# A change to a kernel

A Trainium2 kernel in raw Bass. Each change is traced through the code before it is run; then its result is given, and at the end why.

## The inputs

From the reference program:

~~~python
D_MODEL = 1024
BATCH = 1
SEQ = 512
DEPTH = 2
N_MIXERS = 2
N_HYENA = (DEPTH + 1) // 2
N_RWKV = DEPTH // 2
RMS_EPS = 1e-6
HY_ORDER = 2
HY_N_PROJ = HY_ORDER + 1
HY_SHORT_CONV = 3
HY_EMB = 33
HY_BANDS = (HY_EMB - 1) // 2
HY_FILTER_WIDTH = 64
HY_DECAY_TARGET = 1e-2
HY_FAST_DECAY_PCT = 0.3
HY_SLOW_DECAY_PCT = 1.5
RW_HEAD = 64
RW_HEADS = D_MODEL // RW_HEAD
RW_DECAY_LORA = 64
RW_ICLR_LORA = 64
RW_VRES_LORA = 32
RW_GATE_LORA = 128
RW_GN_EPS = RW_HEAD * 1e-5
RW_N_LERP = 6
D_FF = ((8 * D_MODEL // 3 + 255) // 256) * 256
FFN_CONV = 3
_first_inputs = first_inputs
_narrow_inputs = first_inputs
DEPTH_2 = 1
MLA_HEADS = 4
QK_NOPE_DIM = 64
QK_ROPE_DIM = 32
V_HEAD_DIM = 64
Q_RANK = D_MODEL // 4
KV_RANK = D_MODEL // 8
ROPE_BASE = 10000.0
Q_BLOCK = 128
SG_GROUPS = 4
SG_WIDTH = D_MODEL // 4
SG_CHUNK = 128
CONV_WIDTH = D_MODEL // 4
CONV_K = 3
POOL_WINDOWS = (2, 4, 8, 16)
POOL_WIDTH = D_MODEL // 4
POOL_GROUP = POOL_WIDTH // 4
N_BRANCH = 4
EPS = 1e-6
N_MOD = 6
def setup_inputs(seed=0):
    out = dict(first_inputs(seed))
    for name, value in second_inputs(seed + 1).items():
        if name != "x":
            out[name + "_2"] = value
    for name, value in third_inputs(seed + 2).items():
        if name != "x":
            out[name + "_3"] = value
    return out
def setup_inputs(seed=0):
    import zlib
    import numpy as np
    out = dict(_drawn_inputs(seed))
    spreads = {}
    factors = {'gate_b_2': 3.44,
     'b_dw_3': 5.614,
     'g_conv_ln_3': 3.853,
     'b_conv_ln_3': 3.636,
     'g_out_attn_3': 3.644,
     'g_out_conv_3': 3.742,
     'g_norm2_3': 2.696}
    for name, (base, spread) in spreads.items():
        noise = np.random.default_rng([zlib.crc32(name.encode()), seed]).standard_normal(out[name].shape)
        drawn = base * np.exp(spread * noise) if base else spread * noise
        out[name] = jnp.asarray(drawn.astype(out[name].dtype))
    for name, factor in factors.items():
        out[name] = (out[name] * factor).astype(out[name].dtype)
    return out
~~~

## The kernel

This version passes the check below. Parts that the changes do not touch are left out, as marked.

~~~python
from contextlib import ExitStack, nullcontext
import numpy as np
import concourse.bass as bass
from concourse import mybir
F32 = mybir.dt.float32
F32R = mybir.dt.float32r
I32 = mybir.dt.int32
ACT = mybir.ActivationFunctionType
ALU = mybir.AluOpType
AX = mybir.AxisListType
P = 128
S = 512
D = 1024
DT = D // P
# ... lines 15 to 50 left out
POFF, NPAR = {}, 0
# ... lines 52 to 93 left out
class Steps:
    def __init__(self, eng, sem):
        self.eng, self.sem, self.n = eng, sem, 0
    def go(self, ins):
        ins.then_inc(self.sem, 1)
        self.n += 1
    def carry(self):
        self.eng.sem_inc(self.sem, 1)
# ... lines 102 to 108 left out
    def tell(self, *sems):
        self.settle()
        for s in sems:
            self.eng.sem_inc(s, 1)
# ... lines 113 to 119 left out
        self.st, self.j, self.it, self.body = st, j, it, body
# ... lines 121 to 144 left out
def build(nc, d, out):
    ctx = ExitStack()
    with ctx:
        sems = {}
        def sem(name):
            if name not in sems:
                sems[name] = ctx.enter_context(nc.semaphore(name))
            return sems[name]
# ... lines 153 to 174 left out
        arena = sb("arena", [P, NT, S])
# ... lines 176 to 178 left out
        X = sb("X", [P, DT, S])
        with nc.sbuf_tensor("h_low", [P, DT, S], F32R) as h_low:
            pass
        H = sb("H", [P, DT, S])
        root = sb("root", [P, S])
        par = sb("par", [P, NPAR])
        cst = sb("cst", [P, NCST])
        gp = ctx.enter_context(nc.psum_tensor("gp", [P, BANKS, S], F32))
        aux = ctx.enter_context(nc.psum_tensor("aux", [P, BANKS, S], F32))
        def pcol(name, i=0):
            return par[:, bass.ds(POFF[name] + i, 1)]
# ... lines 190 to 197 left out
        x_ready = sem("x_ready")
# ... lines 199 to 201 left out
        sum_ready, stat_ready = sem("sum_ready"), sem("stat_ready")
        sq_ready, sq_folded = sem("sq_ready"), sem("sq_folded")
# ... lines 204 to 207 left out
        def slab_wait(pe, slab, it=None, per_it=0):
# ... lines 209 to 230 left out
        def split_act(act, slab, st, it=None, per_it=0):
# ... lines 232 to 262 left out
        def split_pe(pe, name, high, low, ksizes=None, before=None, body=8, beside=None, between=None, opening=0):
# ... lines 264 to 269 left out
            def passes(t, s, i, k):
# ... lines 271 to 273 left out
                for q, (wt, x) in enumerate(((w_high, high), (w_high, low), (w_low, high))):
# ... lines 275 to 289 left out
            for t in loop_tiles(pe, st, None, body):
# ... lines 291 to 296 left out
                for s, n in enumerate(kt):
# ... lines 298 to 307 left out
        def high_act(act, a, high, shift=None, keep=False):
            for k in range(DT):
                n_act.h += 1
                act.wait_ge(h_made, n_act.h)
                bias = None if shift is None else pcol("b_ada3", shift * DT + k)
                if keep:
                    a(nc.scalar.activation(H[:, k, :], H[:, k, :], ACT.Identity, bias=bias))
                if bias is None or keep:
                    nc.scalar.activation(high(k), H[:, k, :], ACT.Copy).then_inc(h_high, 1)
                else:
                    nc.scalar.activation(high(k), H[:, k, :], ACT.Identity, bias=bias).then_inc(h_high, 1)
        def split_h_dve(dve, v, high, low, make, shift=None):
            def lower(k):
                dve.wait_ge(h_high, n_dve.high + k + 1)
                if shift is None:
                    nc.vector.tensor_tensor(low(k), H[:, k, :], high(k).bitcast(F32), ALU.subtract).then_inc(h_ready, 1)
                else:
                    nc.vector.scalar_tensor_tensor(out=low(k), in0=H[:, k, :], scalar=pcol("b_ada3", shift * DT + k),
# ... lines 326 to 335 left out
        def split_norm_dve(dve, v, gain, parts, g0=0):
            n_dve.sums += 1
            n_dve.sq += DT
            dve.wait_ge(stat_ready, n_dve.sums)
            split_h_dve(dve, v, tiles_of(parts), tiles_of(parts, DT), lambda k: nc.vector.scalar_tensor_tensor(
                out=H[:, k, :], in0=X[:, k, :], scalar=pcol(gain, g0 + k), in1=root[:], op0=ALU.mult, op1=ALU.mult))
        def split_gain_act(k, gain, g0, high):
            nc.scalar.activation(high(k), X[:, k, :], ACT.Copy, scale=pcol(gain, g0 + k))
        def split_gain_dve(k, gain, g0, high, low):
            nc.vector.scalar_tensor_tensor(out=low(k), in0=X[:, k, :], scalar=pcol(gain, g0 + k),
                                           in1=high(k).bitcast(F32), op0=ALU.mult, op1=ALU.subtract).then_inc(h_ready, 1)
        def residual_gain_act(act, a, name, gain, g0, high, sq):
            base = n_act.x - DT
            def made(k):
                act.wait_ge(x_ready, base + k + 1)
                split_gain_act(k, gain, g0, high)
                nc.scalar.activation(sq(k), X[:, k, :], ACT.Square).then_inc(sq_ready, 1)
            n_act.x += DT
# ... lines 354 to 358 left out
        def residual_gain_dve(dve, v, name, bias, gain, g0, high, low, sq):
            def made(k):
                dve.wait_ge(sq_ready, n_dve.sq + k + 1)
                split_gain_dve(k, gain, g0, high, low)
                if k:
                    fold_dve(v, sq, k)
            for t in loop_tiles(dve, STAGE[name], v):
                consume_wait(dve, t)
                x = X[:, t.j, :]
                v.go(nc.vector.tensor_tensor(x, gp[:, t.bank, :], x, ALU.add) if bias is None else
                     nc.vector.scalar_tensor_tensor(out=x, in0=gp[:, t.bank, :], scalar=bias(t.j), in1=x,
                                                    op0=ALU.add, op1=ALU.add))
                v.tell(drained[t.bank], x_ready)
# ... lines 372 to 377 left out
        def inverse_root(act, a, scale, eps, bank=0, into=None):
            dst = root[:] if into is None else into
            n_act.sums += 1
            nc.scalar.preload_act_table_set("natural_log_exp_and_others")
            act.wait_ge(sum_ready, n_act.sums)
            a(nc.scalar.activation(dst, aux[:, bank, :], ACT.Ln, scale=scale, bias=const(eps) if eps else 0.0))
            nc.scalar.activation(dst, dst, ACT.Exp, scale=-0.5).then_inc(stat_ready, 1)
        def root_act(act, a):
            inverse_root(act, a, 1.0 / D, "eps")
        def root_dve(dve, v):
            n_dve.sums += 1
            n_dve.sq += DT
            dve.wait_ge(stat_ready, n_dve.sums)
# ... lines 391 to 394 left out
        def split_tile_dve(dve, v, src, high, low, done):
            v(nc.vector.tensor_copy(high, src))
            v.go(nc.vector.tensor_tensor(low, src, high, ALU.subtract))
# ... lines 398 to 403 left out
                eng.wait_ge(shared_done, st.shared0 + t.j + 1)
            else:
                eng.wait_ge(slab_done, st.slab0 + st.slabs)
        def shared_tile_done(t, last):
            if t.j < t.st.tiles - 1:
# ... lines 409 to 418 stand in the diff
                split_ahead_act(act, t)
            square(DT - 1)
        def norm_act(act, a, n, src, sq, src_wait, scale, eps="eps", root_wait=None, first=None):
            for k in range(n):
                if first and k == DT - 2:
                    split_first_act(act, first)
                src_wait(k)
                nc.scalar.activation(sq(k), src(k), ACT.Square).then_inc(sq_ready, 1)
            if root_wait:
                root_wait()
            inverse_root(act, a, scale, eps)
        def norm_pe(pe, n, sq):
            if n_pe.sums:
                pe.wait_ge(stat_ready, n_pe.sums)
            for k in range(n):
                n_pe.sq += 1
                pe.wait_ge(sq_ready, n_pe.sq)
                last = nc.tensor.matmul(aux[:, 0, :], ones, sq(k), start=(k == 0), stop=(k == n - 1))
            last.then_inc(sum_ready, 1)
            n_pe.sums += 1
        def folded_norm_pe(pe, sq, apart=True, added=None):
            if n_pe.sums:
                pe.wait_ge(stat_ready, n_pe.sums)
# ... lines 442 to 446 left out
            if apart:
                nc.tensor.matmul(aux[:, 0, :], ones, sq(DT - 2), start=added is None, stop=False)
                pe.wait_ge(sq_ready, n_pe.sq)
            nc.tensor.matmul(aux[:, 0, :], ones, sq(DT - 1), start=not apart, stop=True).then_inc(sum_ready, 1)
            n_pe.sums += 1
# ... lines 452 to 456 left out
        def folds_dve(dve, v, sq, n=DT - 1):
            for k in range(1, n):
                dve.wait_ge(sq_ready, n_dve.sq + k + 1)
                fold_dve(v, sq, k)
            v.tell(sq_folded)
        def norm_dve(dve, v, n, src, gain, dst, done):
            n_dve.sums += 1
            n_dve.sq += n
            dve.wait_ge(stat_ready, n_dve.sums)
            for k in range(n):
                nc.vector.scalar_tensor_tensor(out=dst(k), in0=src(k), scalar=gain(k), in1=root[:],
                                               op0=ALU.mult, op1=ALU.mult).then_inc(done, 1)
        n_pe, n_act, n_dve = Count(), Count(), Count()
        Xk, Hk = (lambda k: X[:, k, :]), (lambda k: H[:, k, :])
        def arena_tiles(base):
            return lambda k: arena[:, base + k, :]
        def x_wait(eng, count):
            base = count.x - DT
            def wait(k):
                if base >= 0:
                    eng.wait_ge(x_ready, base + k + 1)
# ... lines 478 to 480 left out
        def pre_norm_act(act, a, first=None):
            norm_act(act, a, DT, Xk, Hk, x_wait(act, n_act), 1.0 / D, first=first)
            n_act.x += DT
        def root_norm_act(act, a):
            norm_act(act, a, 0, None, None, None, 1.0 / D)
            n_act.x += DT
        def pre_norm_dve(dve, v, gain, g0=0):
            norm_dve(dve, v, DT, Xk, lambda k: pcol(gain, g0 + k), Hk, h_ready)
# ... lines 489 to 496 left out
        def residual_dve(dve, v, name, bias=None, body=8, sq=None, beside=None):
            st = STAGE[name]
            for t in loop_tiles(dve, st, v, body):
                consume_wait(dve, t)
                if bias is None:
                    ins = nc.vector.tensor_tensor(X[:, t.idx, :], gp[:, t.bank, :], X[:, t.idx, :], ALU.add)
                else:
                    ins = nc.vector.scalar_tensor_tensor(out=X[:, t.idx, :], in0=gp[:, t.bank, :],
                                                         scalar=bias(t.idx), in1=X[:, t.idx, :],
                                                         op0=ALU.add, op1=ALU.add)
                v.go(ins)
                v.tell(drained[t.bank], x_ready)
# ... lines 509 to 513 left out
        def copy_act(act, a, name, dst, func=ACT.Copy, bias=None, rows=P, done=None, body=8):
            st = STAGE[name]
            for t in loop_tiles(act, st, a, body):
# ... lines 517 to 519 left out
                kw = {} if bias is None else {"bias": bias(t.idx)}
# ... lines 521 to 563 left out
        def hyena_pe(pe):
            split_x = h_parts_before(pe)
            def beside(j):
                if j == 2:
                    pe.wait_ge(cst_in, 16)
                    folded_norm_pe(pe, arena_tiles(hX1), False)
# ... lines 570 to 604 left out
            pe.wait_ge(stat_ready, 1)
# ... lines 606 to 660 left out
        def hyena_act(act, a):
# ... lines 662 to 669 left out
            for k in range(DT):
                nc.scalar.activation(arena[:, hX1 + k, :], X[:, k, :], ACT.Square).then_inc(sq_ready, 1)
            n_act.x += DT
            split_first_act(act, "hy_in", 2)
            for t in loop_tiles(act, STAGE["hy_in"], a, body=24):
# ... lines 675 to 696 left out
                nc.scalar.activation(arena[:, hX1 + t.idx, :], z, ACT.Identity, scale=pcol("hy_conv_w", 24 + t.idx),
                                     bias=pcol("hy_conv_b", t.idx)).then_inc(hy_copied, 1)
# ... lines 699 to 847 left out
        ADA_GROUP = 4
        def ada_load(sp, i, it=None, per_it=0):
            if i >= 2:
                sp.wait_ge(ada_used, i - 1 if it is None else it * per_it + (i - 1))
            src = d["ada"][i] if it is None else d["ada"][i:][it * per_it]
            sp.dma_start(ADA_W[i % 2], src).then_inc(ada_in[i % 2], 16)
        def ada_dve(dve, v, i, it=None):
# ... lines 855 to 859 left out
            if i % ADA_GROUP == ADA_GROUP - 1:
                first = i - (ADA_GROUP - 1)
                sums = par[:, POFF["mod_sums3"]:POFF["mod_sums3"] + ADA_GROUP]
# ... lines 863 to 879 left out
        def ffn1_act(act, a, layer):
# ... lines 881 to 885 left out
            for t in loop_tiles(act, STAGE[f"up{layer}"], a):
                tmp, z = arena[:, ffT + t.j % 4, :], gp[:, t.bank, :]
                split_ahead_act(act, t)
                if t.it is None and t.j == 0:
                    root_act(act, a)
                    if layer:
                        act.wait_ge(ada_c, 16)
                        act.wait_ge(stat_ready, n_act.sums)
# ... lines 894 to 899 left out
                nc.scalar.activation(tmp, z, ACT.Identity, scale=ff_cols(layer, t, 1),
                                     bias=pcol("ff_conv_b", layer * 2 * F1T + t.idx)).then_inc(aff_ready, 1)
# ... lines 902 to 908 left out
            else:
                squares_beside_act(act, a, f"down{layer}", Xk, arena_tiles(ffX2), x_wait(act, n_act))
        def ffn1_dve(dve, v, layer):
            if layer == 0:
                dve.sem_inc(pair_done, 2)
# ... lines 914 to 1046 left out
        def rwkv_pe(pe):
# ... lines 1048 to 1050 left out
            for n, (w, out, slabs) in enumerate(((side[0], tiles[0], 0), (MU_W, tiles[1], 1), (side[1], tiles[2], 1),
# ... lines 1052 to 1056 left out
                for k in range(DT):
                    if n == 0 and k == 2:
                        folded_norm_pe(pe, arena_tiles(ffX2))
                    if n == 0:
                        pe.wait_ge(x_ready, DT + k + 1)
                    last = nc.tensor.matmul(dst, w[:, k, :], X[:, k, :], start=(k == 0), stop=(k == DT - 1))
                last.then_inc(lora_psum, 1)
                if slabs:
                    pe.wait_ge(lora_psum, F3 + n + 1)
                    pe.sem_inc(slab_done, slabs)
# ... lines 1067 to 1097 left out
            for name in ("rw_a2", "rw_w2"):
# ... lines 1099 to 1101 left out
                for t in loop_tiles(pe, st):
# ... lines 1103 to 1105 left out
                    src = arena[:, wTA, :] if name == "rw_a2" else root[half, :]
# ... lines 1107 to 1329 left out
        def rwkv_act(act, a):
# ... lines 1331 to 1358 left out
            for dst, src, func in ((root[:], RAW_W, ACT.Tanh), (RAW_G, RAW_G, ACT.Sigmoid)):
                nc.scalar.activation(dst, src, func).then_inc(lora_ready, 1)
# ... lines 1361 to 1384 left out
            def decays(nxt, d):
# ... lines 1386 to 1389 left out
                nc.scalar.activation(EX[d], EX[d], ACT.Exp, scale=-KAPPA).then_inc(rw_exp, 1)
# ... lines 1391 to 1427 left out
            def rates(p):
                if p == 2:
                    act.wait_ge(raw_copied, RAW)
                for x, bias in ((arena[:, wA + p, :], pcol("rw_a0", p)), (arena[:, wS + p, :], pcol("rw_w0", p)),
                                (arena[:, wS + DT + p, :], pcol("rw_w0", DT + p))):
                    nc.scalar.activation(x, x, ACT.Sigmoid, bias=bias).then_inc(rkv_ready, 1)
# ... lines 1434 to 1452 left out
            def deviations(i):
                act.wait_ge(rw_var, i + 1)
                nc.scalar.activation(NORMS[:, 32 * i:32 * i + 32], aux[:, 2 + i, 32 * i:32 * i + 32], ACT.Sqrt,
                                     scale=1.0 / HD, bias=const("gn_eps")).then_inc(rw_root2, 1)
# ... lines 1457 to 1469 left out
        def rwkv_pool(pool, g):
            cols = lambda name, at_, n: par[:, POFF[name] + at_:POFF[name] + at_ + DT].unsqueeze(2).broadcast_to((P, DT, n))
            gain = lambda n: cols("norm_mix", DT, n)
# ... lines 1473 to 1530 left out
        def rwkv_dve(dve, v):
# ... lines 1532 to 1742 left out
            def free(t):
                dve.wait_ge(yg_ready, t.j + 1)
                dve.sem_inc(drained[t.bank], 1)
# ... lines 1746 to 1784 left out
        def final_gain_act(act, a):
            base = n_act.x - DT
            def made(k):
                act.wait_ge(x_ready, base + k + 1)
                split_gain_act(k, "norm_mix_pre2", 0, tiles_of(bH))
                nc.scalar.activation(sq_x(k), X[:, k, :], ACT.Square).then_inc(sq_ready, 1)
                nc.scalar.activation(sq_g(k), X[:, k, :], ACT.Square, scale=pcol("final_norm", k)).then_inc(sq_ready, 1)
# ... lines 1792 to 1799 left out
        def final_gain_dve(dve, v, beside):
            def made(k):
                dve.wait_ge(sq_ready, n_dve.sq + 2 * k + 2)
# ... lines 1803 to 1806 left out
            for t in loop_tiles(dve, STAGE["down1"], v):
# ... lines 1808 to 1810 left out
                v.tell(drained[t.bank], x_ready)
# ... lines 1812 to 1825 left out
        def final_roots_act(act, a):
# ... lines 1827 to 1829 left out
            nc.scalar.activation(INV_1, LN_1, ACT.Exp, scale=-1.0).then_inc(final_ln, 1)
            nc.scalar.activation(ROOT_1, LN_1, ACT.Exp, scale=-0.5).then_inc(final_ln, 1)
            act.wait_ge(final_scaled, PAST + 2)
            nc.scalar.activation(LN_2, INV_1, ACT.Ln, scale=1.0 / D, bias=const("eps")).then_inc(final_ln, 1)
            act.wait_ge(final_scaled, PAST + 3)
            nc.scalar.activation(COMB, LN_2, ACT.Exp, scale=-0.5).then_inc(final_ln, 1)
# ... lines 1836 to 1844 left out
        def final_norm_dve(dve, v, lo, hi):
            for k in range(lo, hi):
                nc.vector.scalar_tensor_tensor(out=X[:, k, :], in0=X[:, k, :], scalar=pcol("final_norm", k), in1=ROOT_1,
                                               op0=ALU.mult, op1=ALU.mult).then_inc(x_ready, 1)
# ... lines 1849 to 1854 left out
        def sum_pe(pe, n, src):
            pe.wait_ge(stat_ready, n_pe.sums)
            for k in range(n):
                last = nc.tensor.matmul(aux[:, 0, :], ones, src(k), start=(k == 0), stop=(k == n - 1))
            last.then_inc(sum_ready, 1)
            n_pe.sums += 1
        def mean_act(act, width):
            n_act.sums += 1
            act.wait_ge(sum_ready, n_act.sums)
            nc.scalar.activation(root[:], aux[:, 0, :], ACT.Copy, scale=1.0 / width).then_inc(stat_ready, 1)
        def centre_dve(dve, v, n, src):
            n_dve.sums += 1
            dve.wait_ge(stat_ready, n_dve.sums)
# ... lines 1868 to 1870 left out
        def scale_shift_dve(dve, v, n, src, gain, bias, dst, done):
            n_dve.sums += 1
            n_dve.sq += n
            dve.wait_ge(stat_ready, n_dve.sums)
            for k in range(n):
                v(nc.vector.scalar_tensor_tensor(out=dst(k), in0=src(k), scalar=gain(k), in1=root[:],
                                                 op0=ALU.mult, op1=ALU.mult))
                nc.vector.tensor_scalar(dst(k), dst(k), bias(k), None, ALU.add).then_inc(done, 1)
# ... lines 1879 to 1949 left out
        def attention_dve(dve, v, A, beside=None):
            def maximum(i):
# ... lines 1952 to 1956 left out
                else:
                    nc.vector.tensor_scalar(stat(n, 1), stat(n, 0), u.root, -1.0, ALU.mult, ALU.mult).then_inc(at_max, 1)
# ... lines 1959 to 1970 left out
        relu_ready, f_ready, o_sum = sem("relu_ready"), sem("f_ready"), sem("o_sum")
# ... lines 1972 to 2039 left out
        def two_pool(pool, g):
# ... lines 2041 to 2046 left out
            def add(b, k):
                pool.wait_ge(merged, (1 + (b == 0)) * DT + k + 1)
                pool.wait_ge(weighed, SCANNED + (b == 0) * DT + k + 1)
                nc.gpsimd.tensor_tensor(H[:, k, :], H[:, k, :], arena[:, bG + b * DT + k, :], ALU.add).then_inc(merged, 1)
# ... lines 2051 to 2057 left out
        def two_pe(pe):
            def beside(j):
                if j == 2:
                    final_sums_pe(pe)
                if j == 6:
                    norm_pe(pe, 2, bsq)
                if j == 8:
                    norm_pe(pe, 1, arena_tiles(bOUT + 2))
                if j == 10:
                    pe.wait_ge(in2_ready, 8)
                    sum_pe(pe, 2, arena_tiles(bV))
                if j == 13:
                    norm_pe(pe, 2, arena_tiles(bOUT + 3))
# ... lines 2071 to 2079 left out
            def branch_tile(b, t, bank):
                made, st = (mla_out, sg_out, conv_out, pool_out)[b], STAGE[f"br2_{b}"]
                high, at_high, at_low = BRANCH[b]
                for k in range(2):
# ... lines 2084 to 2087 left out
                    for q, (wt, x) in enumerate(((w_high, high[:, at_high + k, :]), (w_high, br_low[:, at_low + k, :]),
# ... lines 2089 to 2136 left out
            pe.wait_ge(stat_ready, n_pe.sums)
# ... lines 2138 to 2161 left out
            folded_norm_pe(pe, arena_tiles(8))
            constants_pe(5)
            ffn2_pe(pe, 2, lambda j: folded_norm_pe(pe, arena_tiles(8), False) if j == 5 else None)
            folded_norm_pe(pe, arena_tiles(8), added=root[:])
            constants_pe(3)
        def post_norm_act(act, a, name, ready):
            for t in loop_tiles(act, STAGE[name], a):
# ... lines 2169 to 2172 left out
                nc.scalar.activation(arena[:, 8 + t.j, :], arena[:, t.j, :], ACT.Square).then_inc(sq_ready, 1)
            norm_act(act, a, 0, None, None, None, 1.0 / D)
        def post_gain_act(act, gain):
            base = n_act.x - DT
            for k in range(DT):
                act.wait_ge(x_ready, base + k + 1)
                nc.scalar.activation(fH[:, k, :], X[:, k, :], ACT.Copy, scale=pcol(gain, k)).then_inc(h_high, 1)
                nc.scalar.activation(arena[:, 8 + k, :], X[:, k, :], ACT.Square).then_inc(sq_ready, 1)
            n_act.x += DT
        def mean_error_act(act, a):
            n_act.sums += 1
            act.wait_ge(sum_ready, n_act.sums)
            a(nc.scalar.activation(root[:], aux[:, 0, :], ACT.Square, scale=1.0 / D, bias=const("eps")))
            nc.scalar.activation(root[:], root[:], ACT.Copy, scale=EPS * D / P).then_inc(stat_ready, 1)
        def post_norm_dve(dve, v, gain, after=None):
            n_dve.sums += 1
            n_dve.sq += DT
            dve.wait_ge(stat_ready, n_dve.sums)
            for k in range(DT):
                o = arena[:, k, :]
                v(nc.vector.scalar_tensor_tensor(out=o, in0=o, scalar=pcol(gain, k), in1=root[:],
                                                 op0=ALU.mult, op1=ALU.mult))
                nc.vector.tensor_tensor(X[:, k, :], X[:, k, :], o, ALU.add).then_inc(x_ready, 1)
                if after and k:
                    after(k - 1)
            if after:
                after(DT - 1)
            n_dve.x += DT
        def post_gain_dve(dve, v, gain):
            def lower(k):
                dve.wait_ge(h_high, n_dve.high + k + 1)
                split_gain_dve(k, gain, 0, tiles_of(fH), tiles_of(fH, DT))
            post_norm_dve(dve, v, "norm_mix_post2", lower)
            folds_dve(dve, v, arena_tiles(8), DT)
            n_dve.sums += 1
            n_dve.sq += DT
# ... lines 2209 to 2214 stand in the diff
                if t.j == 0:
                    final_roots_act(act, a)
                act.wait_ge(in2_scaled, PAST + t.j + 1)
                a.go(nc.scalar.activation(arena[:, t.j, :], gp[:, t.bank, :],
                                          ACT.Gelu_apprx_tanh if bU <= t.j < bCX else ACT.Copy))
                a.tell(drained[t.bank], in2_ready)
                if t.j == 2:
                    for k in range(3):
                        nc.scalar.activation(arena[:, bOUT + k, :], arena[:, bCQ + k, :], ACT.Square).then_inc(sq_ready, 1)
                if t.j == 6:
                    inverse_root(act, a, 1.0 / 256, "eps")
                if t.j == 8:
                    act.wait_ge(lat_ready, 2)
                    inverse_root(act, a, 1.0 / 128, "eps")
# ... lines 2229 to 2231 left out
                if t.j == 11:
                    act.wait_ge(ln_c, 1)
                    for k in range(2):
                        nc.scalar.activation(arena[:, bOUT + 3 + k, :], arena[:, bV + k, :], ACT.Square).then_inc(sq_ready, 1)
                if t.j == 13:
                    inverse_root(act, a, 1.0 / 256, "eps")
            def gates(name, first, free):
                for t in loop_tiles(act, STAGE[name], a, body=16):
# ... lines 2240 to 2243 left out
                    a.go(nc.scalar.activation(arena[:, bG + t.j, :], gp[:, t.bank, :], ACT.Sigmoid,
                                              bias=pcol("gate_b2", first + t.j)))
# ... lines 2246 to 2283 left out
            for k in range(DT):
                act.wait_ge(merged, 3 * DT + k + 1)
                nc.scalar.activation(bH[:, k, :], H[:, k, :], ACT.Copy).then_inc(out_high, 1)
            split_first_act(act, "out2", 2, 3)
            post_norm_act(act, a, "out2", o_ready)
            post_gain_act(act, "norm_ffn_pre2")
# ... lines 2290 to 2297 stand in the diff
                v(nc.vector.tensor_copy(ang, POS[RP].bitcast(I32)))
                v(nc.vector.tensor_scalar(ang, ang, const("invf")[RP], None, ALU.mult))
                v(nc.vector.tensor_copy(s, ang))
            elif step == 1:
                reduce_angle(v, nc.vector, s, t)
# ... lines 2303 to 2311 left out
        def two_dve(dve, v):
            def latent(n, base, gain):
                norm_dve(dve, v, n, arena_tiles(base), lambda k: pcol(gain, k), arena_tiles(base), lat_ready)
            for t in loop_tiles(dve, STAGE["in2"], v, body=16):
# ... lines 2316 to 2324 left out
                if t.j == 11:
                    centre_dve(dve, v, 2, arena_tiles(bV))
                if t.j == 14:
                    scale_shift_dve(dve, v, 2, arena_tiles(bV), lambda k: pcol("sg_ln_g2", k), lambda k: pcol("sg_ln_b2", k),
                                    arena_tiles(bV), ln_ready)
# ... lines 2330 to 2346 left out
            def pool_level(i, lv):
                x, lag = arena[:, bP + i, :], 1 << lv
                src = arena[:, bOUT + 2 + (lv - 1) % 2, :] if lv else x
                dst = arena[:, bOUT + 2 + lv % 2, :]
                v.go(nc.vector.tensor_copy(dst[:, 0:lag], src[:, 0:lag]))
                v(nc.vector.tensor_tensor(dst[:, lag:S], src[:, lag:S], src[:, 0:S - lag], ALU.add))
# ... lines 2353 to 2371 left out
            def gated(b):
                for t in loop_tiles(dve, STAGE[f"br2_{b}"]):
                    g, m = arena[:, bG + (b % 2) * DT + t.j, :], H[:, t.j, :]
# ... lines 2375 to 2378 left out
                    else:
                        v(nc.vector.tensor_tensor(g, gp[:, t.bank, :], g, ALU.mult))
                        dve.sem_inc(drained[t.bank], 1)
# ... lines 2382 to 2427 left out
            def out_low(k):
                dve.wait_ge(out_high, SCANNED + k + 1)
                nc.vector.tensor_tensor(bH[:, DT + k, :], H[:, k, :], bH[:, k, :].bitcast(F32),
# ... lines 2431 to 2440 left out
            folds_dve(dve, v, arena_tiles(8))
            dve.sem_inc(f_ready, 2)
# ... lines 2443 to 2445 left out
            for t in loop_tiles(dve, STAGE["ff2b_2"], v):
                o = arena[:, t.idx, :]
                dve.wait_ge(o_ready, DT + t.j + 1)
                consume_wait(dve, t)
                v.go(nc.vector.tensor_tensor(o, gp[:, t.bank, :], o, ALU.add))
# ... lines 2451 to 2457 stand in the diff
        SELM = lambda qb: arena[:, 34 + qb, 0:(qb + 1) * P]
        SCORE, WORK = arena[:, 38, :], arena[:, 40, :]
        REL = lambda n: arena[:, 39 + 2 * (n % 2), :]
        ROOT_AT = arena[:, 39, :]
        IW = arena[:, 45, 0:4 * AH]
# ... lines 2463 to 2484 left out
        in3_at = lambda tile: IN3.index(tile) + 1
# ... lines 2486 to 2503 left out
        pair_stat = lambda i, kind: root[:, 8 * (i % 2) + 2 * kind:8 * (i % 2) + 2 * kind + 2]
# ... lines 2505 to 2526 left out
            return [n for (tile, _), heads in table.items() if tile == j for n in heads]
        TAPS = range(OWN_TAPS, CONVK - 1)
        cv_quad, cv_prod = f_comb, hy_ready
        cv_in, cv_freed = x_in[0:2], lora_ready
        CV_IN0, CV_FREED0 = 16, 3
# ... lines 2532 to 2537 stand in the diff
            split_pool(pool, g, run, AHEAD, 11)
            g(nc.gpsimd.memset(POOL_PAD[:, 0:CONVK - 1], 0.0))
            def product(i, pad):
                pool.wait_ge(in3_ready, in3_at(dCG + i))
                g(nc.gpsimd.tensor_tensor(pad[:, CONVK - 1:], arena[:, dCA + i, :], arena[:, dCG + i, :], ALU.mult))
# ... lines 2543 to 2566 left out
            for i in range(2):
                for q, at_ in enumerate(QUAD_AT[i]):
# ... lines 2569 to 2589 left out
                pool.wait_ge(cv_sq, USED + k + 1)
                g(nc.gpsimd.tensor_tensor(CV_SQ(k), CV_SQ(k), CV_SQ(k - 1), ALU.add))
            g.tell(cv_folded)
            pool.wait_ge(cv_stat, USED + 2)
            for k in range(4):
# ... lines 2595 to 2601 stand in the diff
                    g, w = k % 4, POFF["iw3"] + k * AH
                    last = nc.tensor.matmul(aux[g * GROUP:(g + 1) * GROUP, 1, :], par[:, w:w + GROUP], H[:, k, :],
                                            start=(k < 4), stop=(k >= 4), skip_group_check=True)
                last.then_inc(iw_psum, 1)
            def index_weights_turned():
# ... lines 2607 to 2613 left out
            pe.wait_ge(stat_ready, n_pe.sums)
# ... lines 2615 to 2624 left out
            def index(heads):
                for n in heads:
                    qb, h = n // AH + 1, n % AH
                    if n == 0:
                        pe.wait_ge(ro_ready, 5)
                    if n == 2 * AH:
                        pe.wait_ge(ro_ready, len(ROTATED))
                    if n >= 3:
                        pe.wait_ge(ix_relu, n - 2)
                    nc.tensor.matmul(ix_bank(n)[:, 0:(qb + 1) * P], arena[half(h), dIQ + h // 2, qb * P:(qb + 1) * P],
                                     arena[half(h), dIK, 0:(qb + 1) * P], start=True, stop=True).then_inc(ix_psum, 1)
            def head_sums_of(i):
                n_pe.sq += 1
                pe.wait_ge(sq_ready, n_pe.sq)
# ... lines 2639 to 2662 left out
            def beside_in3b(j, k):
                if (j, k) in IN3B_TURN:
                    turn(IN3B_TURN[j, k])
                if (j, k) in IN3B_INDEX:
                    index(IN3B_INDEX[j, k])
# ... lines 2668 to 2672 left out
            for t in loop_tiles(pe, st):
                bank_wait(pe, t)
                for k in range(DT):
# ... lines 2676 to 2682 left out
                    if (t.j, k) in V3_INDEX:
                        index(V3_INDEX[t.j, k])
                    last = nc.tensor.matmul(gp[:, t.bank, :], H[:, k, t.j * P:(t.j + 1) * P],
# ... lines 2686 to 2692 left out
            def channel_sum(n, src):
                pe.wait_ge(cv_folded, USED + n + 1)
                nc.tensor.matmul(aux[:, 3, :], ones, src, start=True, stop=True).then_inc(cv_sum, 1)
# ... lines 2696 to 2722 left out
            folded_norm_pe(pe, Hk)
# ... lines 2724 to 2782 left out
        def out3_pe(pe, channel_sum):
# ... lines 2784 to 2801 left out
            for t in tiles[0:RING]:
                products(t, range(4, DT)).then_inc(slab_done, 1)
            for t in tiles[RING:]:
                bank_wait(pe, t)
                slab_wait(pe, st.slab0 + t.j)
# ... lines 2807 to 2813 stand in the diff
                    w = (n // AH + 2) * P
                    act.wait_ge(ix_psum, n + 1)
                    if n >= 2:
                        act.wait_ge(ix_used, n - 1)
                    nc.scalar.activation(REL(n)[:, 0:w], ix_bank(n)[:, 0:w], ACT.Relu).then_inc(ix_relu, 1)
            def keep(t, tile):
                dst, src = arena[:, tile, :], gp[:, t.bank, :]
                if dQ <= tile < dV:
                    i = tile - dQ
                    a.go(nc.scalar.activation(dst, src, ACT.Copy, scale=pcol("g_q3" if i < 4 else "g_k3")))
                    if i >= 2:
                        act.wait_ge(hd_sq, i - 1)
                    a.go(nc.scalar.activation(hsq(i), src, ACT.Square))
                    a.tell(drained[t.bank], in3_ready, sq_ready)
                else:
                    a.go(nc.scalar.activation(dst, src, ACT.Sigmoid if dCG <= tile < dIQ else ACT.Copy))
                    a.tell(drained[t.bank], in3_ready)
            round_masks_act(a, mask3)
            nc.scalar.preload_act_table_set("sigmoid_and_others")
# ... lines 2833 to 2852 left out
            for t in loop_tiles(act, STAGE["in3b"]):
                relus(relus_of(IN3B_INDEX, t.j))
                if t.j == 11:
                    act.wait_ge(hd_sq, 2 * AH // 2)
                    nc.scalar.activation(HST, aux[:, 0, 0:4 * 2 * AH], ACT.Sqrt, scale=1.0 / HD,
                                         bias=const("eps")).then_inc(hd_root, 1)
# ... lines 2859 to 2882 left out
            def root_of(dst, src):
                a(nc.scalar.activation(dst, src, ACT.Ln, scale=1.0 / 512, bias=const("eps")))
                return nc.scalar.activation(dst, dst, ACT.Exp, scale=-0.5)
# ... lines 2886 to 2891 left out
            def square(k, done):
                nc.scalar.activation(CV_SQ(k), arena[:, dCV + k, :], ACT.Square).then_inc(done, 1)
            def beside(i):
                if i == 0:
                    taps(20, len(TAPS))
                if i in (2, 6):
                    act.wait_ge(cv_prod, i // 4 + 1)
                    a.go(nc.scalar.activation(arena[:, dCV + 2 + i // 4, :], aux[:, 3, :], ACT.Identity,
                                              bias=pcol("b_dw3", 2 + i // 4)))
# ... lines 2901 to 2914 left out
            nc.scalar.preload_act_table_set("natural_log_exp_and_others")
# ... lines 2916 to 2918 left out
            for k in range(4):
                act.wait_ge(cl_ready, k + 1)
                a(nc.scalar.activation(arena[:, dCV + k, :], arena[:, dCV + k, :], ACT.Silu, scale=pcol("g_conv_ln3", k),
                                       bias=pcol("b_conv_ln3", k)))
                square(k, cv_silu)
            nc.scalar.preload_act_table_set("natural_log_exp_and_others")
            channel_root(2)
            pre_norm_act(act, a, "ff1a_3")
# ... lines 2927 to 2930 left out
        def pairs_act(act, beside):
            def exp(i):
# ... lines 2933 to 2935 left out
                for h in range(2):
                    nc.scalar.activation(arena[:, chances(i) + h, 0:nk_of(i)], gp[:, 2 * (i % 2) + h, 0:nk_of(i)], ACT.Exp,
                                         bias=pair_stat(i, 1)[:, h:h + 1], scale=head_root(i, 1, h),
# ... lines 2939 to 2957 left out
        def pairs_dve(dve, v, beside):
            def maximum(i):
                dve.wait_ge(at_score, PAIR0 + i + 1)
                v(nc.vector.tensor_reduce(pair_stat(i, 0), gp[:, score_banks(i), 0:nk_of(i)], AX.X, ALU.max))
# ... lines 2962 to 2974 left out
        def modulated_norm_dve(dve, v, gain, high, low, shift=None):
            n_dve.sums += 1
            n_dve.sq += DT
            dve.wait_ge(stat_ready, n_dve.sums)
            split_h_dve(dve, v, high, low, lambda k: nc.vector.scalar_tensor_tensor(
                out=H[:, k, :], in0=X[:, k, :], scalar=pcol(gain, k), in1=root[:], op0=ALU.mult, op1=ALU.mult), shift)
        def gated_residual_dve(dve, v, name, gate, body=8, sq=None):
            for t in loop_tiles(dve, STAGE[name], v, body):
# ... lines 2983 to 2986 left out
                v.tell(drained[t.bank], x_ready)
# ... lines 2988 to 2990 left out
        def three_dve(dve, v):
# ... lines 2992 to 3017 left out
            def scores(qb):
                sc = SCORE[:, 0:(qb + 1) * P]
                for h in range(AH):
# ... lines 3021 to 3028 left out
                    dve.sem_inc(ix_used, 1)
# ... lines 3030 to 3128 left out
        def store(sp):
            for k in range(DT):
                sp.wait_ge(x_ready, DT * (X_UPDATES - 1) + k + 1)
                sp.dma_start(out[k], X[:, k, :]).then_inc(out_stored, 16)
# ... lines 3133 to 3182 left out
        def _(sp):
            w = d["weights"]
            sp.dma_start(par[:], d["par"]).then_inc(par_in, 16)
            for k in range(DT // 2):
                sp.dma_start(X[:, 2 * k:2 * k + 2, :], d["x"][:, 2 * k:2 * k + 2, :]).then_inc(x_in[k], 16)
# ... lines 3188 to 3444 left out
~~~

## The check

Each version is built for the chip and then run in the instruction-level simulator with its race detector on. The run must end, and the outputs must be finite and agree with the reference within bounds. A version can fail by a data race, a semaphore race, a deadlock, NaN or inf, wrong values, a read of memory that it has not written, or a refusal by the build. The simulator fills memory that was never written with NaN and refuses most reads of bytes that still belong to an earlier tile.

## Change 1, to the kernel above

~~~diff
--- before.py
+++ after.py
@@ -409,10 +409,12 @@
                 last.then_inc(shared_done, 1)
         def at(base, t, per):
             return base + per * t.j if t.it is None else t.it * (per * t.body) + (base + per * t.j)
-        def squares_beside_act(act, a, name, src, sq, src_wait):
+        def squares_beside_act(act, a, name, src, sq, src_wait, gained=None):
             def square(k):
                 src_wait(k)
                 nc.scalar.activation(sq(k), src(k), ACT.Square).then_inc(sq_ready, 1)
+                if gained:
+                    gained(k)
             for t in loop_tiles(act, STAGE[name], a):
                 if t.j:
                     square(t.j - 1)
@@ -2209,6 +2211,50 @@
             n_dve.high += DT
             n_dve.h += DT
         o_ready = sem("o_ready")
+        o_root, x_pooled = sem("o_root"), sem("x_pooled")
+        O_POOL, O_ADDED, O_DVE = (0, 1), 2, tuple(range(3, DT))
+        O_ORDER = (3, 4, 0, 5, 6, 1, 7, 2)
+        O_ROOT = aux[:, 1, :]
+        def shared_root_act(act, a):
+            n_act.sums += 1
+            nc.scalar.preload_act_table_set("natural_log_exp_and_others")
+            act.wait_ge(sum_ready, n_act.sums)
+            a(nc.scalar.activation(root[:], aux[:, 0, :], ACT.Ln, scale=1.0 / D, bias=0.0))
+            nc.scalar.activation(O_ROOT, root[:], ACT.Exp, scale=-0.5).then_inc(stat_ready, 1)
+            nc.scalar.activation(root[:], root[:], ACT.Exp, scale=-0.5).then_inc(o_root, 1)
+        def shared_update_pool(pool, g):
+            pool.wait_ge(o_root, 1)
+            for k in O_POOL:
+                o = arena[:, k, :]
+                g(nc.gpsimd.tensor_tensor(o, o, root[:], ALU.mult))
+                nc.gpsimd.tensor_tensor(X[:, k, :], X[:, k, :], o, ALU.add).then_inc(x_pooled, 1)
+            o = arena[:, O_ADDED, :]
+            nc.gpsimd.tensor_tensor(o, o, root[:], ALU.mult).then_inc(x_pooled, 1)
+        def shared_update_dve(dve, v, gain):
+            n_dve.sums += 1
+            n_dve.sq += DT
+            dve.wait_ge(stat_ready, n_dve.sums)
+            for i, k in enumerate(O_DVE):
+                o = gp[:, i % 2, :]
+                v(nc.vector.scalar_tensor_tensor(out=o, in0=arena[:, k, :], scalar=pcol(gain, k), in1=O_ROOT,
+                                                 op0=ALU.mult, op1=ALU.mult))
+                nc.vector.tensor_tensor(X[:, k, :], X[:, k, :], o, ALU.add).then_inc(x_ready, 1)
+            dve.wait_ge(x_pooled, len(O_POOL) + 1)
+            nc.vector.tensor_tensor(X[:, O_ADDED, :], X[:, O_ADDED, :], arena[:, O_ADDED, :], ALU.add).then_inc(x_ready, 1)
+            dve.wait_ge(x_ready, n_dve.x + DT - len(O_POOL))
+            dve.sem_inc(x_ready, len(O_POOL))
+            n_dve.x += DT
+        def shared_squares_act(act, a):
+            mine = n_act.x - DT
+            for k in O_ORDER:
+                if k in O_POOL:
+                    act.wait_ge(x_pooled, O_POOL.index(k) + 1)
+                else:
+                    mine += 1
+                    act.wait_ge(x_ready, mine)
+                nc.scalar.activation(H[:, k, :], X[:, k, :], ACT.Square).then_inc(sq_ready, 1)
+            inverse_root(act, a, 1.0 / D, "eps")
+            n_act.x += DT
         def two_act(act, a):
             for t in loop_tiles(act, STAGE["in2"], a, body=16):
                 split_ahead_act(act, t)
@@ -2290,8 +2336,10 @@
             ffn2_relu_act(act, a, 2, 0, 16, lambda j: mean_error_act(act, a) if j == 7 else None)
             copy_act(act, a, "ff2a_2", arena_tiles(0), done=o_ready)
             ffn2_relu_act(act, a, 2, 1)
-            squares_beside_act(act, a, "ff2b_2", arena_tiles(0), arena_tiles(8), lambda k: act.wait_ge(o_sum, k + 1))
-            inverse_root(act, a, 1.0 / D, None)
+            squares_beside_act(act, a, "ff2b_2", arena_tiles(0), arena_tiles(8), lambda k: act.wait_ge(o_sum, k + 1),
+                               gained=lambda k: k in O_POOL + (O_ADDED,) and a.go(nc.scalar.activation(
+                                   arena[:, k, :], arena[:, k, :], ACT.Copy, scale=pcol("norm_ffn_post2", k))))
+            shared_root_act(act, a)
         def trig_dve(v, step):
             ang, s, c, t = ANG[RP], SIN[RP], COS[RP], TMP[RP]
             if step == 0:
@@ -2451,7 +2499,7 @@
                 v.tell(drained[t.bank], o_sum)
                 if t.j == DT - 2:
                     folds_dve(dve, v, arena_tiles(8))
-            post_norm_dve(dve, v, "norm_ffn_post2")
+            shared_update_dve(dve, v, "norm_ffn_post2")
         trig_done = sem("trig_done")
         dCA, dCG, dIQ, dIK, dQ, dK, dV, dAT, dCV = 0, 4, 8, 12, 13, 17, 21, 25, 29
         ROTC, ROTS = arena[:, 33, :], arena[:, 34, :]
@@ -2532,6 +2580,7 @@
         def three_pool(pool, g):
             run = ("in3a", "in3b")
             split_pool(pool, g, run, 0, AHEAD)
+            shared_update_pool(pool, g)
             pool.wait_ge(x_ready, 7 * DT)
             pool.dma_start(ROTC, d["rotc"]).then_inc(rot_in, 16)
             pool.dma_start(ROTS, d["rots"]).then_inc(rot_in, 16)
@@ -2595,7 +2644,7 @@
                 nc.gpsimd.tensor_tensor(arena[:, dCV + k, :], arena[:, dCV + k, :], CV_ROOT, ALU.mult).then_inc(cl_ready, 1)
             ffn2_pool(pool, g, 3)
         def three_pe(pe):
-            norm_pe(pe, DT, Hk)
+            norm_pe(pe, DT, lambda i: Hk(O_ORDER[i]))
             constants_pe(5)
             def index_weights():
                 for k in range(DT):
@@ -2807,7 +2856,7 @@
                 products(t, range(DT)).then_inc(slab_done, 1)
         def three_act(act, a):
             assert n_act.x == 7 * DT
-            pre_norm_act(act, a)
+            shared_squares_act(act, a)
             high_act(act, a, tiles_of(H3_high), 0, True)
             def relus(heads):
                 for n in heads:
~~~

### Trace

1. The hunks, in order.
- `squares_beside_act` takes `gained`, called after each square.
- New code: semaphores `o_root` and `x_pooled`; `O_ROOT = aux[:, 1, :]`; `shared_root_act`, `shared_update_pool`, `shared_update_dve` (scratch in `gp` banks 0 and 1), `shared_squares_act`.
- `two_act`: ACT scales arena tiles 0, 1, 2 in place by `norm_ffn_post2`, then runs `shared_root_act`.
- `two_dve`: `post_norm_dve` becomes `shared_update_dve`.
- `three_pool`: the Pool share goes between `split_pool` and the `x_ready` wait.
- `three_pe`: squares are summed in `O_ORDER`.
- `three_act`: `pre_norm_act` becomes `shared_squares_act`.

2. `gained`. `k in O_POOL + (O_ADDED,) and a.go(...)` parses as `(k in (0, 1, 2)) and ...`. At t.j=1 `square(0)` waits `o_sum` 1, squares tile 0 into arena 8, then scales tile 0 in place. At t.j=3 tile 2 is scaled. At the end `square(7)` runs and `gained(7)` does nothing. Does the scaling spoil the sum of squares? The square of the same tile is issued first on ACT, and the folds use arena 8 upward. DVE's write of tile k precedes `o_sum` because `tell` settles first. Other callers leave `gained=None`. Closed.

3. `shared_root_act`. `n_act.sums` rises by one as in `inverse_root`, and the wait is the same `sum_ready`. Ln goes into `root` inside `a(...)`, as the old `inverse_root` did before its dependent Exp. The old `root` contents were PE's `added=root[:]` operand; `sum_ready` is on the last matmul of that group, after that read. Exp from `root` to `O_ROOT` increments `stat_ready`; a second Exp overwrites `root` and increments `o_root`. Can the second overwrite `root` under the first's read? Likely not: the first is issued ahead of the second on ACT, and the second itself reads exactly the `root` that it overwrites. The scale is unchanged: 1/D with bias 0, the epsilon still coming from `added`.

4. Who relies on `stat_ready` for `root`? It now fires before `root` is final. DVE's new update reads only `O_ROOT`. Pool waits `o_root` 1. PE waits `stat_ready` only to reuse aux bank 0, whose Ln read is complete by then. Closed.

5. Operand legality. ACT writes fp32 to PSUM, which is allowed. The DVE multiply has `in0=arena` in SBUF and `in1=O_ROOT` in PSUM; the add has X in SBUF and `gp` in PSUM. The PSUM page of the Trainium skill allows one PSUM tensor input per VectorE instruction, and each has one. Pool touches arena, `root` and X, all SBUF. Its last operand, tile 2, is SBUF as well. Closed.

6. DVE loop. i=0: k=3, bank 0; i=1: k=4, bank 1; i=2: k=5, bank 0; i=4: k=7, bank 0. Is the read by the i=0 add over before the i=2 write? The i=1 multiply follows that add in the queue and `v(...)` holds until it is complete; with the strict FIFO the add is complete too. Each add reads a product that `v` has waited for.

7. Are `gp` banks 0 and 1 free of ff2b_2? DVE itself read each ff2b_2 tile, with `v.tell` settling, and the `stat_ready` wait lies after the sum over all eight tiles. The next PE users are in3a matmuls on H, which need this normalisation's `stat_ready`, hence every square, hence each `x_ready` that DVE raised after reading `gp`. `constants_pe(3)` runs beside this code and its output bank is in left-out lines; nothing printed shows it touching `gp` 0, 1 or aux 1.

8. aux bank 1. ACT writes it, DVE reads it after `stat_ready`. The later PE writer is `index_weights`, which reads normalised H and so comes after the whole chain; its first four matmuls use `start=True`. PE's `norm_pe` writes aux bank 0, a different bank, while DVE reads bank 1. Closed.

9. Pool. For k=0: multiply by `root` through `g`, then add into X, `x_pooled` 1; k=1 gives 2; the tile 2 multiply gives 3. The old X tiles 0 and 1 come from DVE's earlier `x_ready` updates. Their ACT and DVE readers in the post-gain stage come before ff1a_2, hence before `o_root`. The scaled tiles come from ACT instructions ahead of `o_root`, and `a(...)` in the root step waits the Steps count that `a.go` raised. The multiply-to-add dependence is partition-local and waited. Closed.

10. Counts on `x_ready`. `three_act` asserts `n_act.x == 56`, so `mine` starts at 48. ACT's order 3, 4, 0, 5, 6, 1, 7, 2 waits 49, 50, `x_pooled` 1, 51, 52, `x_pooled` 2, 53, 54. DVE increments for 3, 4, 5, 6, 7 and then 2: 49 to 54, the same tiles in the same order. DVE then waits `n_dve.x + 6` and adds 2, reaching 56, which is what Pool's `wait_ge(x_ready, 7 * DT)` needs. `n_dve.x` must be 48; `post_norm_dve` adds DT per update, but some other additions are in left-out lines. The wait before `sem_inc` keeps the extra increments from satisfying 49 to 54 early.

11. Could there be a cycle? DVE waits `x_pooled` 3 after its own five tiles. Pool reaches that after `split_pool` of the AHEAD slabs, a prefetch that was already ahead of the `x_ready` 56 wait. Could it depend on the new update? Its slots are released by ff2b_2 matmuls, as far as the printed lines show. ACT waits on both, and neither waits on ACT after `o_root`. No cycle.

12. H and `norm_pe`. ACT fills H[3], H[4], H[0], ... and PE's i-th `sq_ready` reads `Hk(O_ORDER[i])`, so square and matmul agree. The first H write still waits `x_ready` 49, as before.

13. Reuse of `root`. `shared_squares_act` ends in `inverse_root`, writing `root` after `sum_ready`. Pool's last `root` read raised `x_pooled` 3, DVE waited it and raised `x_ready` 54, ACT waited 54 before the last square. Ordered. DVE's later reads of X[0] and X[1] come after `stat_ready`, past the squares of those tiles. Arena 0 to 7 is rewritten by in3 results after the same chain.

14. Arithmetic: tiles 0 to 2 are (o·gain)·root, the others o·gain·root, each added once to X: eight tiles, 2+1+5. Updates and sums counts are unchanged.

15. Weighing. No printed line yields a fault. The riskiest access is Pool reading `root` while ACT will rewrite it; `dve.wait_ge(x_pooled, len(O_POOL) + 1)` before the last `x_ready` closes it. What remains open is the bank of `constants_pe` and the value of `n_dve.x`. The forecast is a pass.

Verdict before the run: it passes the check (chance of passing: 77 in 100).

### Result

The version passed the check. It also gave the right result on a Trainium2 chip.

## Why change 1 passed

A near version failed with a semaphore race:

~~~text
SemaphoreRace: Activation (I-18878) waits for semaphore $110 x_ready >= 53, which can be met by DVE (I-24114) (incremented it to 53) and also by DVE (I-24117) (incremented it to 56): on hardware the wait may pass after either.
~~~

From that version to this one:

~~~diff
--- before.py
+++ after.py
@@ -2242,4 +2242,5 @@
             dve.wait_ge(x_pooled, len(O_POOL) + 1)
             nc.vector.tensor_tensor(X[:, O_ADDED, :], X[:, O_ADDED, :], arena[:, O_ADDED, :], ALU.add).then_inc(x_ready, 1)
+            dve.wait_ge(x_ready, n_dve.x + DT - len(O_POOL))
             dve.sem_inc(x_ready, len(O_POOL))
             n_dve.x += DT
~~~

The fragile place is the `x_ready` count in `shared_update_dve`. DVE raises it once per add, for tiles 3, 4, 5, 6, 7 and then 2, taking it from 48 to 54. `dve.sem_inc(x_ready, len(O_POOL))` then adds 2 on behalf of Pool's tiles. ACT in `shared_squares_act` waits 53 for tile 7 and 54 for tile 2.

The adds increment on completion, but `sem_inc` is a sequencer instruction. The Trainium skill (PSUM page) states that the sequencer waits only for earlier instructions to be dispatched. `dve.wait_ge(x_pooled, len(O_POOL) + 1)` orders Pool's work, not DVE's last adds. With tile 7's add in flight at 52, an early +2 gives 54, and ACT could square X[7] and X[2] before their adds land.

The near version lacked only `dve.wait_ge(x_ready, n_dve.x + DT - len(O_POOL))`. Its message says the wait `x_ready >= 53` can be met by I-24114, which took it to 53, or by I-24117, which took it to 56: likely the tile 7 add and the `sem_inc`. The added line holds the +2 until 54 is reached, so only the adds meet 53 and 54. The rule comes from the message, the mechanism from the skill page.

The trace in hindsight. The forecast was right. Step 10 decided it: it matched the waits 49 to 54 tile by tile with the adds and named the wait before `sem_inc` as the guard. Step 15 named a different access as riskiest, Pool's read of `root`, though the near version shows the `sem_inc` as the weak place. Steps 7, 9 and 11 rested partly on left-out lines: the bank of `constants_pe`, the waits that put the post-gain readers before `ff1a_2` and the body of `split_pool`. Step 10 left `n_dve.x` open; the near message's 53 and 56 fit a base of 48. The pass and the chip's right result show no harm from the doubts in steps 7 and 11.

To carry over. When a change adds a standalone `sem_inc` to a semaphore that the same engine's earlier compute instructions also raise on completion, and waits count those increments part-way, check that it is ordered after their increments, as by a wait for their full count before it, or after the waits that count them; a wait on another engine's semaphore orders it only if that semaphore's increment itself comes after those increments or those waits.
